# A change to a kernel

A Trainium2 kernel in raw Bass. Each change is traced through the code before it is run; then its result is given, and at the end why.

## The inputs

From the reference program:

~~~python
D_MODEL = 2048
BATCH = 1
SEQ = 256
DEPTH = 1
CHUNK = 64
EPS = 1e-6
ATTN_HEADS = 16
ATTN_KV_HEADS = 2
ATTN_HEAD_DIM = 64
ATTN_GROUP = ATTN_HEADS // ATTN_KV_HEADS
ATTN_WIDTH = ATTN_HEADS * ATTN_HEAD_DIM
ATTN_KV_WIDTH = ATTN_KV_HEADS * ATTN_HEAD_DIM
WINDOW = 128
WINDOW_CHUNKS = WINDOW // CHUNK
HG_WIDTH = D_MODEL - ATTN_WIDTH
HG_EXPAND = 128
HG_HEADS = HG_WIDTH // HG_EXPAND
HG_KEY_DIM = HG_EXPAND
HG_VAL_DIM = HG_WIDTH // HG_HEADS
HG_KEY_WIDTH = HG_HEADS * HG_KEY_DIM
D_MIX = ATTN_WIDTH + HG_WIDTH
D_FF = 5632
CONV_WIDTH = 3
SPLIT_SIZES = (ATTN_WIDTH, ATTN_KV_WIDTH, ATTN_KV_WIDTH, HG_KEY_WIDTH, HG_KEY_WIDTH, HG_WIDTH, HG_WIDTH)
SPLIT_POINTS = tuple(int(s) for s in np.cumsum(SPLIT_SIZES)[:-1])
D_IN_PROJ = int(sum(SPLIT_SIZES))
kernel_name = "hybrid_swa_hgrn2_convffn"
_drawn_inputs = setup_inputs
def setup_inputs(seed: int = 0) -> dict:
    key = jax.random.key(seed)
    ks = jax.random.split(key, 16)
    nrm = jax.random.normal
    return {
        "x": nrm(ks[0], (BATCH, SEQ, D_MODEL), jnp.float32),
        "attn_norm": 1.0 + 0.02 * nrm(ks[1], (DEPTH, D_MODEL), jnp.float32),
        "w_in": nrm(ks[2], (DEPTH, D_MODEL, D_IN_PROJ), jnp.float32) * D_MODEL ** -0.5,
        "q_norm": 1.0 + 0.02 * nrm(ks[3], (DEPTH, ATTN_HEAD_DIM), jnp.float32),
        "k_norm": 1.0 + 0.02 * nrm(ks[4], (DEPTH, ATTN_HEAD_DIM), jnp.float32),
        "attn_sinks": 0.5 * nrm(ks[5], (DEPTH, ATTN_HEADS), jnp.float32),
        "hg_lb_logits": 0.5 * nrm(ks[6], (DEPTH + 1, HG_KEY_WIDTH), jnp.float32),
        "hg_norm": 1.0 + 0.02 * nrm(ks[7], (DEPTH, HG_VAL_DIM), jnp.float32),
        "w_out": nrm(ks[8], (DEPTH, D_MIX, D_MODEL), jnp.float32) * D_MIX ** -0.5,
        "ffn_norm": 1.0 + 0.02 * nrm(ks[9], (DEPTH, D_MODEL), jnp.float32),
        "w_ffn_up": nrm(ks[10], (DEPTH, D_MODEL, 2 * D_FF), jnp.float32) * D_MODEL ** -0.5,
        "ffn_conv_w": nrm(ks[11], (DEPTH, CONV_WIDTH, 2 * D_FF), jnp.float32) * CONV_WIDTH ** -0.5,
        "ffn_conv_b": 0.01 * nrm(ks[12], (DEPTH, 2 * D_FF), jnp.float32),
        "w_ffn_down": nrm(ks[13], (DEPTH, D_FF, D_MODEL), jnp.float32) * D_FF ** -0.5,
    }
def setup_inputs(seed=0):
    import zlib
    import numpy as np
    out = dict(_drawn_inputs(seed))
    spreads = {}
    factors = {'attn_norm': 3.967,
     'q_norm': 8.0,
     'k_norm': 8.0,
     'attn_sinks': 8.0,
     'hg_norm': 6.236,
     'ffn_norm': 11.593,
     'ffn_conv_b': 24.499}
    for name, (base, spread) in spreads.items():
        noise = np.random.default_rng([zlib.crc32(name.encode()), seed]).standard_normal(out[name].shape)
        drawn = base * np.exp(spread * noise) if base else spread * noise
        out[name] = __import__('jax').numpy.asarray(drawn.astype(out[name].dtype))
    for name, factor in factors.items():
        out[name] = (out[name] * factor).astype(out[name].dtype)
    return out
~~~

## The kernel

This version passes the check below. Parts that the changes do not touch are left out, as marked.

~~~python
import concourse.bass as bass
from concourse import mybir
from contextlib import ExitStack
F32 = mybir.dt.float32
F32R = mybir.dt.float32r
I32 = mybir.dt.int32
ACT = mybir.ActivationFunctionType
ALU = mybir.AluOpType
AX = mybir.AxisListType.X
P = 128
D_MODEL, SEQ, CHUNK = 2048, 256, 64
EPS = 1e-6
HEADS, KV_HEADS, HEAD_DIM = 16, 2, 64
HG_HEADS, HG_DIM = 8, 128
D_FF, CONV = 5632, 3
KT = D_MODEL // P
KT_FF = D_FF // P
TT = SEQ // P
RING = 4
HALF_UNIT = 512
FREE = 1
BANK_PAIRS = 2
GC = 256
GT = 512
# ... lines 25 to 37 left out
UP_GROUPS = D_FF // GC
OUT_GROUPS = D_MODEL // GT
COLUMN_TILES = [slice(0, HALF), slice(HALF, P)]
NARROW_TILES = [slice(k, k + NARROW) for k in range(0, P, NARROW)]
CHUNKS = KT // 4
Q_F0 = 1 + Q_GROUPS
QUADS_OUT = KT // 8
# ... lines 45 to 51 stand in the diff
KEYS = 2 * P
PENALTIES = 12
FAR = -1e34
ROW = P * 4
EXP_MAX = 2.0 ** 62
FORGET_MIN = 2.0 ** -63
def hybrid_layer(nc, x, attn_norm, w_in, q_norm, k_norm, sinks, lb_logits, hg_norm, w_out,
                 ffn_norm, w_up, conv_w, conv_b, w_down, out):
    ctx = ExitStack()
    with ctx:
        def sb(name, shape, dt=F32):
            return ctx.enter_context(nc.sbuf_tensor(name, shape, dt))
        def sem(name):
            return ctx.enter_context(nc.semaphore(name))
        def align_next(name):
            start = nc.sbuf_base + -nc.sbuf_base % 32
            if start % ROW:
                sb(name, [P, (-start % ROW) // 4])
# ... lines 70 to 75 stand in the diff
        ident = sb("ident", [P, P])
        head_mean = sb("head_mean", [P, P])
        all_mean = sb("all_mean", [P, P])
        neg_sink = sb("neg_sink", [P, HEADS])
        sink = sb("sink", [P, HEADS])
        eps = sb("eps", [P, 1])
        rows = sb("rows", [P, 1 + 1 + CONV, P])
        N_SMALL = 2 * HG_HEADS + 3 + 2 * KT
# ... lines 84 to 104 left out
        def region(name, size):
            align_next("ahead_of_" + name)
            sb(name, [P, size // 4])
            return [nc.sbuf_base - size, nc.sbuf_base]
        def sb_at(place, name, shape, dt=F32):
            size = 4
            for n in shape[1:]:
                size *= n
            start = place[0]
            place[0] += size
            place[0] += -place[0] % ROW
            assert place[0] <= place[1], name
            return nc.alloc_sbuf_tensor_at(name, shape, dt, offset=start)
        small = region("small_region", 8448)
        place = list(small)
# ... lines 120 to 123 left out
        place = list(small)
        U = sb_at(place, "U", [P, 2, SEQ + 2])
        C = sb_at(place, "C", [P, 2, 2, SEQ])
        large = region("large_region", KT_FF * 2 * SEQ * 4)
        place = list(large)
# ... lines 129 to 150 left out
        place = list(setup_place)
        apart = sb_at(place, "apart", [P, KEYS])
        place = [large[0] + KT // 2 * 2 * SEQ * 4, large[0] + KT * 2 * SEQ * 4]
        kz = sb_at(place, "kz", [P, KV_HEADS * 2, SEQ])
        vt = sb_at(place, "vt", [P, 3, P])
        QN = sb_at(place, "QN", [P, 2, SEQ])
        PR = sb_at(place, "PR", [P, 4, KEYS])
        top = sb_at(place, "top", [P, 4, TT])
        place = list(setup_place)
        PT = sb_at(place, "PT", [P, 2, 2, 2, 2, P])
        exp_sink = sb("exp_sink", [P, 2, TT, 4])
        den = sb("den", [P, 2, TT, 4])
        place = list(shared)
# ... lines 164 to 169 stand in the diff
        units_split = sem("units_split")
        units_used = sem("units_used")
        groups_evacuated = sem("groups_evacuated")
        x_loaded = [sem(f"x_loaded{t}") for t in range(TT)]
        second_gains_loaded = sem("second_gains_loaded")
        gains_loaded, small_loaded, conv_loaded = sem("gains_loaded"), sem("small_loaded"), sem("conv_loaded")
        ident_made, banks_cleared, mean_cleared, all_mean_made = (
            sem("ident_made"), sem("banks_cleared"), sem("mean_cleared"), sem("all_mean_made"))
        pool_done, masks_made, cols_made, params_made = (
            sem("pool_done"), sem("masks_made"), sem("cols_made"), sem("params_made"))
        setup_step, mask_step, dist_made = sem("setup_step"), sem("mask_step"), sem("dist_made")
        param_step, param_exp = sem("param_step"), sem("param_exp")
        rows_transposed, xk_cleared = sem("rows_transposed"), sem("xk_cleared")
        w_in_taken = sem("w_in_taken")
        half_hi, half_split = sem("half_hi"), sem("half_split")
        penalties_made, q_eps_from = sem("penalties_made"), sem("q_eps_from")
        x_squared, x_summed, x_rms, x_rs, row_spread, row_made = (
            sem("x_squared"), sem("x_summed"), sem("x_rms"), sem("x_rs"),
            sem("row_spread"), sem("row_made"))
        x_transposed, h_hi, h_lo, u_summed = (
            sem("x_transposed"), sem("h_hi"), sem("h_lo"), sem("u_summed"))
        att_squared, att_mean, att_ln, att_rs, k_normed = (
            sem("att_squared"), sem("att_mean"), sem("att_ln"), sem("att_rs"), sem("k_normed"))
        kz_made, v_transposed, vt_made = (
            sem("kz_made"), sem("v_transposed"), sem("vt_made"))
        scores_made, biased, max_made, top_made = (
            sem("scores_made"), sem("biased"), sem("max_made"), sem("top_made"))
        exp_made, p_transposed, pt_made, pv_made = (
            sem("exp_made"), sem("p_transposed"), sem("pt_made"), sem("pv_made"))
        sink_made, den_summed, den_inverted, p_scaled = (
            sem("sink_made"), sem("den_summed"), sem("den_inverted"), sem("p_scaled"))
        att_hi, att_lo = sem("att_hi"), sem("att_lo")
        sg_clamped, sg_exp, sg_ln, sg_made = (
            sem("sg_clamped"), sem("sg_exp"), sem("sg_ln"), sem("sg_made"))
        forget_scaled, forget_made, log_made, k_made, sum_made = (
            sem("forget_scaled"), sem("forget_made"), sem("log_made"), sem("k_made"), sem("sum_made"))
        exponents_made, decays_made, silu_q, q_scaled, silu_g = (
            sem("exponents_made"), sem("decays_made"), sem("silu_q"), sem("q_scaled"), sem("silu_g"))
        centre_made = sem("centre_made")
        halves_copied, halves_added = sem("halves_copied"), sem("halves_added")
        v_made, levels_made, st_written, st_turn, st_made, negated = (
            sem("v_made"), sem("levels_made"), sem("st_written"), sem("st_turn"), sem("st_made"),
            sem("negated"))
        o_made, o_squared, o_ln, o_rs = sem("o_made"), sem("o_squared"), sem("o_ln"), sem("o_rs")
        o_gated, o_turned, hg_hi, hg_lo = sem("o_gated"), sem("o_turned"), sem("hg_hi"), sem("hg_lo")
# ... lines 215 to 222 stand in the diff
        w_out_v = w_out.rearrange("(k p) n -> p k n", p=P)
        w_up_v = w_up.rearrange("(k p) n -> p k n", p=P)
        w_down_v = w_down.rearrange("(k p) n -> p k n", p=P)
        x_v = x.rearrange("(t p) n -> p t n", p=P)
        out_v = out.rearrange("(t p) n -> p t n", p=P)
        def pair_of(group):
            b = 2 * ((group + 1) % BANK_PAIRS)
            return bank[b], bank[b + 1]
        bank_x = [bank[4], bank[5], bank[6], bank[7], bank[1], bank[2], bank[3], bank[4]]
        X_BANKS = 7
        bank_rows = bank[5]
        bank_s, bank_p = bank[2:4], bank[4:6]
        low_banks, high_banks = [bank[0], bank[6]], [bank[1], bank[7]]
# ... lines 236 to 243 left out
        bank_scores = [bank[2:4], bank[4:6]]
        bank_o = bank[4]
        IG_QUADS = [Q_F0 + 4 * j + c for j in range(PAIRS) for c in (2, 3)]
        OF_I, OF_G = slice(0, GC), slice(GC, 2 * GC)
        CROSS, WITHIN = slice(P, 2 * P), 2 * P
        def loads_until(quad):
            if isinstance(quad, int):
                return quad + 1 + sum(q <= quad for q in IG_QUADS)
# ... lines 252 to 257 stand in the diff
        block = ctx.enter_context(nc.Block())
        @block.sync
        def _(sp):
            def load_unit(quad, i, view, row, rows_n, col, cols_n):
                sp.wait_ge(units_split, quad * RING + i + 1)
                sp.dma_start(raw[:, i, :].rearrange("p (k n) -> p k n", k=rows_n),
                             view[:, row:row + rows_n, bass.ds(col, cols_n)]).then_inc(loaded[i], 16)
            def load_channels(quad, view, col):
                for i in range(RING):
                    load_unit(quad, i, view, 4 * i, 4, col, GC)
            for t in range(TT):
                sp.dma_start(xt[:, t, :], x_v[:, t, :]).then_inc(x_loaded[t], 16)
# ... lines 270 to 272 left out
            for i in range(2):
                c = slice(i * HEAD_DIM, (i + 1) * HEAD_DIM)
                sp.dma_start(rows[Q_GAIN:Q_GAIN + 1, 0, c], q_norm).then_inc(small_loaded, 16)
                sp.dma_start(rows[K_GAIN:K_GAIN + 1, 0, c], k_norm).then_inc(small_loaded, 16)
            sp.dma_start(rows[HG_GAIN:HG_GAIN + 1, 0, :], hg_norm).then_inc(small_loaded, 16)
# ... lines 278 to 283 left out
            sp.dma_start(sink[:, :], sinks.broadcast_to([P, HEADS])).then_inc(conv_loaded, 16)
            with sp.Fori(0, Q_GROUPS) as g:
                load_channels(g + 1, w_in_v, g * GC + COL_Q)
            def load_i_and_g(quad, j):
                for u in range(2 * RING):
                    q, i = quad + u // RING, u % RING
                    sp.wait_ge(units_split, q * RING + i + 1)
                    for k in range(2):
                        sp.dma_start(raw[:, i, k * GT:(k + 1) * GT].rearrange("p (a n) -> p a n", a=2),
                                     w_ig_v[:, 2 * u + k, :, bass.ds(j * GC, GC)]).then_inc(loaded[i], 16)
            load_channels(Q_F0, w_in_v, COL_HF)
            load_channels(Q_F0 + 1, w_in_v, COL_HQ)
            with sp.Fori(0, PAIRS - 1) as j:
                load_i_and_g(j * 4 + Q_F0 + 2, j)
                load_channels(j * 4 + Q_F0 + 4, w_in_v, j * GC + COL_HF + GC)
                load_channels(j * 4 + Q_F0 + 5, w_in_v, j * GC + COL_HQ + GC)
            load_i_and_g(Q_OUT - 2, PAIRS - 1)
            with sp.Fori(0, OUT_GROUPS) as n:
                for c in range(QUADS_OUT):
                    for i in range(RING):
                        load_unit(n * QUADS_OUT + Q_OUT + c, i, w_out_v, 8 * c + 2 * i, 2, n * GT, GT)
# ... lines 305 to 315 stand in the diff
            pool.sem_inc(units_used, RING)
            pool.sem_inc(groups_evacuated, BANK_PAIRS)
            for s in (st_made, ab_made):
                pool.sem_inc(s, FREE)
            pool.memset(ident[:, :], 0.0).then_inc(setup_step, 1)
            pool.wait_ge(setup_step, 1)
            pool.affine_select(out=ident[:, :], in_=ident[:, :], compare_op=ALU.not_equal, fill=1.0,
# ... lines 323 to 359 left out
        def _(act):
# ... lines 361 to 365 left out
            def make_hi(quad, i):
                act.wait_ge(loaded[i], loads_until(quad) * 16)
                act.wait_ge(units_used, quad * RING + i + 1)
                act.copy(w_hi[:, i, :], raw[:, i, :]).then_inc(units_hi, 1)
# ... lines 370 to 394 left out
            act.wait_ge(loaded[0], loads_until(0) * 16)
            act.copy(w_hi[:, 0, 0:HALF_UNIT], raw[:, 0, 0:HALF_UNIT]).then_inc(half_hi, 1)
            act.copy(w_hi[:, 0, HALF_UNIT:], raw[:, 0, HALF_UNIT:]).then_inc(units_hi, 1)
# ... lines 398 to 418 left out
            def spread_row(n):
                act.wait_ge(row_spread, n + 1)
                act.copy(x_rms_row[:, :], bank[6][:, 0:SEQ]).then_inc(row_made, 1)
# ... lines 422 to 441 left out
            act.copy(vt[:, :, :].rearrange("p t c -> p (t c)"), bank_p[0][:, 0:3 * P]).then_inc(vt_made, 1)
            make_hi(2, 1)
            make_hi(2, 2)
            def copy_halves(quad, n, banks):
                act.wait_ge(units_used, (quad + 2) * RING)
# ... lines 447 to 452 left out
                for b in range(2):
                    act.copy(RS[:, b * SEQ:(b + 1) * SEQ], banks[b][:, SEQ:2 * SEQ]).then_inc(halves_copied, 1)
# ... lines 455 to 498 left out
            def sigmoid_exp(taken, src):
                act.wait_ge(w_in_taken, taken)
                act.activation(SG[:, :], src, ACT.Exp, scale=-1.0).then_inc(sg_exp, 1)
# ... lines 502 to 511 left out
            def q_slot(j, quad, attention_ends=False):
# ... lines 513 to 518 left out
                for h in range(2):
                    act.activation(FE[:, h, :], SG[:, h * SEQ:(h + 1) * SEQ], ACT.Identity,
                                   scale=one_lb[:, bass.ds(j * 2 + h, 1)],
                                   bias=lb[:, bass.ds(j * 2 + h, 1)]).then_inc(forget_scaled, 1)
# ... lines 523 to 555 left out
            def f_slot_of_next(j, quad, last=False):
                act.wait_ge(units_used, (quad + 1) * RING)
# ... lines 558 to 593 left out
            def second_norm(n):
                act.wait_ge(groups_evacuated, G_OUT + n + 1 + BANK_PAIRS)
# ... lines 596 to 620 left out
            def last_tap(n, ab, g):
                act.wait_ge(groups_evacuated, n + BANK_PAIRS + G_UP + 1)
                for c in range(2):
                    col = g * 2 + ab * (N_CONV // 2) + c
                    act.activation(C[:, ab, c, :], U[:, c, 2:SEQ + 2], ACT.Identity,
                                   scale=cols[:, bass.ds(col + conv_col(2), 1)],
                                   bias=cols[:, bass.ds(col + C_BIAS, 1)]).then_inc(tap2, 1)
# ... lines 628 to 637 left out
            def b_work(g, quad):
# ... lines 639 to 641 left out
                make_hi(quad, 2)
                act.wait_ge(ab_made, g + 1 + FREE)
                act.copy(gated[:, bass.ds(g * 2, 2), 0:SEQ], C[:, 1, :, :]).then_inc(gated_hi, 1)
                make_hi(quad, 3)
            with act.Fori(0, UP_GROUPS - 1) as g:
                a_work(g, g * 2 + Q_UP + 2)
# ... lines 648 to 668 stand in the diff
                dve.wait_ge(units_hi, quad * RING + i + 1)
                dve.tensor_tensor(w_lo[:, i, :], raw[:, i, :], w_hi[:, i, :].bitcast(F32), ALU.subtract)\
                    .then_inc(units_split, 1)
            def evacuate(group, n, units, dst):
                dve.wait_ge(units_used, units + RING)
                b0, b1 = pair_of(group)
                dve.tensor_reduce(dst[:, 0, :], b0[:, :].rearrange("p (h t) -> p t h", h=2), AX, ALU.add)
                dve.tensor_reduce(dst[:, 1, :], b1[:, :].rearrange("p (h t) -> p t h", h=2), AX, ALU.add)\
                    .then_inc(u_summed, 1)
                dve.wait_ge(u_summed, n + 1)
                dve.tensor_tensor(dst, dst, x_rms_row[:, :].rearrange("p (c t) -> p c t", c=1)
                                  .broadcast_to([P, 2, SEQ]), ALU.mult).then_inc(groups_evacuated, 1)
# ... lines 681 to 700 left out
            def take(quad, src, dst):
                dve.wait_ge(units_used, (quad + 2) * RING)
# ... lines 703 to 705 left out
            def take_halves(n, banks, dst):
                add_halves(n, banks, dst).then_inc(halves_added, 1)
# ... lines 708 to 726 left out
            dve.tensor_copy(cols[:, 0:KT], bank[0][:, 0:KT]).then_inc(cols_made, 1)
# ... lines 728 to 730 left out
            dve.tensor_tensor(w_lo[:, 0, 0:HALF_UNIT], raw[:, 0, 0:HALF_UNIT], w_hi[:, 0, 0:HALF_UNIT].bitcast(F32),
                              ALU.subtract).then_inc(half_split, 1)
            dve.wait_ge(units_hi, 1)
            dve.tensor_tensor(w_lo[:, 0, HALF_UNIT:], raw[:, 0, HALF_UNIT:], w_hi[:, 0, HALF_UNIT:].bitcast(F32),
                              ALU.subtract).then_inc(units_split, 1)
# ... lines 736 to 742 left out
            first, second = slice(0, CHUNK), slice(CHUNK, P)
            later = apart[first, P:KEYS]
            dve.tensor_scalar(later, far[first], float(CHUNK), None, ALU.add).then_inc(dist_made, 1)
# ... lines 746 to 750 left out
            dve.memset(dist[first, CHUNK:P], FAR).then_inc(dist_made, 1)
# ... lines 752 to 758 left out
            dve.tensor_reduce(ss[:, :], ss_part[:, :, 0:2], AX, ALU.add).then_inc(q_eps_from, 1)
            dve.wait_ge(q_eps_from, 1)
            dve.tensor_scalar(q_eps[:, :], ss[:, :], EPS / D_MODEL, EPS * EPS, ALU.mult, ALU.add).then_inc(x_summed, 1)
# ... lines 762 to 769 left out
            dve.tensor_tensor(lb_t[:, 2, :], l1, lb_t[:, 0, :], ALU.subtract).then_inc(param_step, 1)
            dve.wait_ge(param_exp, 1)
            dve.tensor_tensor(lb_t[:, 3, :], lb_t[:, 1, :], lb_t[:, 2, :], ALU.add).then_inc(param_step, 1)
# ... lines 773 to 777 left out
            dve.tensor_scalar(one_lb[:, :], lb[:, :], -1.0, 1.0, ALU.mult, ALU.add).then_inc(params_made, 1)
# ... lines 779 to 797 left out
            def bias_and_max(g, pair):
                first = g * 4 + 2 * pair
# ... lines 800 to 813 left out
                dve.wait_ge(biased, first + 2)
                if g:
                    dve.wait_ge(sink_made, first - 2)
# ... lines 817 to 892 left out
            def q_slot(j, quad, attention_ends=False):
# ... lines 894 to 929 left out
                dve.scalar_tensor_tensor(QB[:, :].rearrange("p (n w) -> p n w", w=BLOCK), in_blocks, 2.0,
                                         centre.broadcast_to([P, 2 * SEQ // BLOCK, BLOCK]),
                                         ALU.mult, ALU.subtract).then_inc(exponents_made, 1)
# ... lines 933 to 955 left out
            def gather_scores(j, h):
# ... lines 957 to 966 left out
                for l, w in enumerate(MASKED_LEVELS):
# ... lines 968 to 970 left out
                    dve.sem_inc(st_turn, 1)
# ... lines 972 to 977 left out
                dve.sem_inc(st_turn, 1)
# ... lines 979 to 1019 left out
            def add_to_x(group, units, n):
                dve.wait_ge(units_used, units + RING)
                c = bass.ds(n * GT, GT)
                for t in range(TT):
                    last = dve.tensor_tensor(xt[:, t, c], xt[:, t, c], pair_of(group)[t][:, :], ALU.add)
                last.then_inc(groups_evacuated, 1)
# ... lines 1026 to 1042 left out
            dve.wait_ge(x_squared, 2 * TT + TT * OUT_GROUPS)
            dve.tensor_reduce(ss[:, :], ss_part[:, :, :], AX, ALU.add).then_inc(x_summed, 1)
# ... lines 1045 to 1047 left out
            def taps(n, ab, g, quad):
                dst = U[:, :, 2:SEQ + 2]
                evacuate(G_UP + ab, n, (n + Q_UP + 1) * RING, dst)
                make_lo(quad, 0)
                for tap, before, after in ((1, tap2, tap1), (0, tap1, tap0)):
                    for c in range(2):
                        col = g * 2 + ab * (N_CONV // 2) + c + conv_col(tap)
                        dve.wait_ge(before, n * 2 + c + 1)
                        dve.scalar_tensor_tensor(C[:, ab, c, :], U[:, c, tap:tap + SEQ],
                                                 cols[:, bass.ds(col, 1)], C[:, ab, c, :],
                                                 ALU.mult, ALU.add).then_inc(after, 1)
# ... lines 1059 to 1063 left out
            def b_work(g, quad):
# ... lines 1065 to 1072 left out
                dve.tensor_tensor(gated[:, bass.ds(g * 2, 2), SEQ:2 * SEQ], C[:, 1, :, :],
                                  gated[:, bass.ds(g * 2, 2), 0:SEQ].bitcast(F32), ALU.subtract)\
                    .then_inc(gated_lo, 1)
                make_lo(quad, 3)
            with dve.Fori(0, UP_GROUPS - 1) as g:
                a_work(g, g * 2 + Q_UP + 2)
# ... lines 1079 to 1098 stand in the diff
                return pe.transpose(dst, src, ident[0:n, 0:n])
            def keep_busy(times):
                for _ in range(times):
                    pe.matmul(bank[7][:, 0:P], all_mean[:, :], all_mean[:, :], start=True, stop=True)
            def turn_x(n, t):
                for i in range(2):
                    last = transpose(bank_x[n][:, i * SEQ + t * P:i * SEQ + (t + 1) * P],
                                     xt[:, t, (2 * n + i) * P:(2 * n + i + 1) * P])
                if t == TT - 1:
                    last.then_inc(x_transposed, 1)
            def second_norm(n):
                pe.wait_ge(groups_evacuated, G_OUT + n + 1 + BANK_PAIRS)
# ... lines 1111 to 1117 left out
            def unit_channels(quad, i, banks, in_the_middle=None):
                pe.wait_ge(units_split, quad * RING + i + 1 + RING)
# ... lines 1120 to 1141 left out
                last.then_inc(units_used, 1)
            def k_tile_w_in(i, tile, k, dst):
                x_hi, x_lo = hs[:, tile, 0:SEQ], hs[:, tile, SEQ:2 * SEQ]
                for b in range(2):
                    c = slice(k * GC + b * P, k * GC + (b + 1) * P)
                    o = dst[:, b * SEQ:(b + 1) * SEQ]
                    pe.matmul(o, w_hi[:, i, c], x_hi, start=(tile == 0 and b == 0), stop=False,
                              skip_group_check=True)
                    pe.matmul(o, w_hi[:, i, c], x_lo, start=False, stop=False, skip_group_check=True)
                    last = pe.matmul(o, w_lo[:, i, c], x_hi, start=False, stop=(tile == KT - 1),
                                     skip_group_check=True)
                return last
            def unit_w_in(quad, i, dst):
                pe.wait_ge(units_split, quad * RING + i + 1 + RING)
# ... lines 1156 to 1162 stand in the diff
                    for k in range(2):
                        hi, lo = w_hi[:, i, k * GT:(k + 1) * GT], w_lo[:, i, k * GT:(k + 1) * GT]
                        x_hi = src[:, k0 + k, t * P:(t + 1) * P]
                        x_lo = src[:, k0 + k, SEQ + t * P:SEQ + (t + 1) * P]
# ... lines 1167 to 1174 stand in the diff
            pe.wait_ge(ident_made, 1)
            pe.wait_ge(banks_cleared, 1)
            pe.wait_ge(gains_loaded, 16)
            transpose(bank[0][:, 0:KT], rows[0:KT, 0, :], KT).then_inc(rows_transposed, 1)
            keep_busy(3)
            pe.wait_ge(x_loaded[0], 16)
# ... lines 1181 to 1185 left out
            def first_unit(i):
                for k in range(4):
                    if k == 0:
# ... lines 1189 to 1191 left out
                        else:
                            pe.wait_ge(units_split, i + 1 + RING)
                    if k == 2:
                        pe.wait_ge(h_lo, 2 * i + 2)
                        if i == 0:
                            pe.wait_ge(units_split, 1 + RING)
                    last = k_tile_w_in(i, 4 * i + k, k, bank[0])
                last.then_inc(units_used, 1)
# ... lines 1200 to 1287 left out
            def attention(g, quad):
                dst = banks_att[quad]
# ... lines 1290 to 1307 left out
            def unit_i_and_g(quad, i, j, u):
                pe.wait_ge(units_split, quad * RING + i + 1 + RING)
                for t in range(TT):
                    for k in range(2):
                        hi, lo = w_hi[:, i, k * GT:(k + 1) * GT], w_lo[:, i, k * GT:(k + 1) * GT]
                        x_hi = hs[:, 2 * u + k, t * P:(t + 1) * P]
                        x_lo = hs[:, 2 * u + k, SEQ + t * P:SEQ + (t + 1) * P]
# ... lines 1315 to 1318 left out
                last.then_inc(units_used, 1)
# ... lines 1320 to 1413 left out
            for n in range(OUT_GROUPS):
                pe.wait_ge(groups_evacuated, G_OUT + n + 1)
                for u in range(KT // 2):
                    if n == 0 and 2 * u >= KT // 2:
                        pe.wait_ge(hg_lo, u - KT // 4 + 1)
# ... lines 1419 to 1425 left out
            def turn_last():
                second_norm(OUT_GROUPS - 1)
            pe.wait_ge(groups_evacuated, G_UP + 1)
            for i in range(RING):
                pe.wait_ge(h_lo, (CHUNKS + i + 1) * TT)
                unit_channels(Q_UP, i, pair_of(G_UP), turn_last if i == 1 else None)
            pe.wait_ge(groups_evacuated, G_UP + 2)
            for i in range(RING):
                unit_channels(Q_UP + 1, i, pair_of(G_UP + 1))
                if i == 0:
                    spread_rms(1)
            with pe.Fori(1, UP_GROUPS) as g:
                for ab in range(2):
# ... lines 1439 to 1453 stand in the diff
def kernel(**inputs):
    import numpy as _np
    import concourse.bacc as _bacc
    from concourse import mybir as _mybir
    from concourse.bass_utils import run_bass_kernel_spmd as _run
    nc = _bacc.Bacc("TRN2", target_bir_lowering=False, num_devices=1)
# ... lines 1460 to 1471 left out
~~~

## The check

Each version is built for the chip and then run in the instruction-level simulator with its race detector on. The run must end, and the outputs must be finite and agree with the reference within bounds. A version can fail by a data race, a semaphore race, a deadlock, NaN or inf, wrong values, a read of memory that it has not written, or a refusal by the build. The simulator fills memory that was never written with NaN and refuses most reads of bytes that still belong to an earlier tile. The race detector takes semaphore waits and drains, with what follows from them, as order. Queue order serves between TensorE's matmuls and transposes, except in the row-tile case below; on another engine it does not order a compute instruction's write after an earlier compute instruction's read, whatever the distance. It also counts as data races, when nothing orders them, two engines on one PSUM bank and 32-partition quadrant, reads included; two matmuls from different row tiles of one tiling mode into one bank and quadrant; and two Pool instructions in which different Q7 cores both read or both write the same 16 partitions, the cores being counted from each operand's start partition. A wait on an engine's compute instruction covers its earlier compute instructions. Most reads of SBUF or PSUM bytes last written under another tensor's name are refused, padding included.

## Change 1, to the kernel above

~~~diff
--- before.py
+++ after.py
@@ -45,7 +45,10 @@
 Q_OUT = Q_F0 + 4 * PAIRS
 Q_UP = Q_OUT + QUADS_OUT * OUT_GROUPS
 Q_DOWN = Q_UP + 2 * UP_GROUPS
-DOWN_UNITS = KT_FF // 2
+QUADRUPLES = KT_FF // 2
+COLUMN_PAIRS = OUT_GROUPS // 2
+SEVEN_PRODUCTS = list(range(6, 20, 2))
+SEVENS = len(SEVEN_PRODUCTS)
 G_OUT = 0
 G_UP = G_OUT + OUT_GROUPS
 G_DOWN = G_UP + 2 * UP_GROUPS
@@ -70,6 +73,7 @@
         align_next("ahead_of_tiles")
         xt = sb("xt", [P, TT, D_MODEL])
         hs = sb("hs", [P, KT, 2 * SEQ], F32R)
+        hs_region = [nc.sbuf_base - KT * 2 * SEQ * 4, nc.sbuf_base]
         raw = sb("raw", [P, RING, 1024])
         w_hi = sb("w_hi", [P, RING, 1024], F32R)
         w_lo = sb("w_lo", [P, RING, 1024], F32R)
@@ -164,6 +168,23 @@
         squares = sb_at(place, "squares", [P, TT, D_MODEL])
         place = list(large)
         gated = sb_at(place, "gated", [P, KT_FF, 2 * SEQ], F32R)
+        place = list(small)
+        t_hi = sb_at(place, "t_hi", [P, 4, GT], F32R)
+        place = list(small)
+        whole = sb_at(place, "whole", [P, 2, 4, P])
+        sums = sb_at(place, "sums", [P, 2, 4, P])
+        place = list(hs_region)
+        s_hi = sb_at(place, "s_hi", [P, SEVENS, 4, P], F32R)
+        s_lo = sb_at(place, "s_lo", [P, SEVENS, 4, P], F32R)
+        t13_place = list(place)
+        t13 = sb_at(place, "t13", [P, 2, GT])
+        t13_lo = sb_at(t13_place, "t13_lo", [P, 2, GT], F32R)
+        t24_place = region("t24_region", 2 * GT * 4)
+        place = list(t24_place)
+        t24 = sb_at(place, "t24", [P, 2, GT])
+        place = list(t24_place)
+        t24_lo = sb_at(place, "t24_lo", [P, 2, GT], F32R)
+        partial = rows[:, 0:4, :].rearrange("p a b -> p (a b)")
         bank = [ctx.enter_context(nc.psum_tensor(f"bank{i}", [P, 512], F32)) for i in range(8)]
         loaded = [sem(f"loaded{i}") for i in range(RING)]
         units_hi = sem("units_hi")
@@ -215,8 +236,15 @@
         u_cleared, tap2, tap1, tap0 = sem("u_cleared"), sem("tap2"), sem("tap1"), sem("tap0")
         silu_a, ab_made, gated_hi, gated_lo = (
             sem("silu_a"), sem("ab_made"), sem("gated_hi"), sem("gated_lo"))
-        first_tile_done = sem("first_tile_done")
-        last_added = sem("last_added")
+        summed_step, s_made, s_rounded, s_split = (
+            sem("summed_step"), sem("s_made"), sem("s_rounded"), sem("s_split"))
+        plain_hi, plain_split, t2_made, t4_made = (
+            sem("plain_hi"), sem("plain_split"), sem("t2_made"), sem("t4_made"))
+        t13_made, t13_hi, t24_hi, t13_split, t24_split, t_used = (
+            sem("t13_made"), sem("t13_hi"), sem("t24_hi"), sem("t13_split"), sem("t24_split"), sem("t_used"))
+        partial_copied, partial_step, q5_added, merged = (
+            sem("partial_copied"), sem("partial_step"), sem("q5_added"), sem("merged"))
+        bank_done, out_added = sem("bank_done"), sem("out_added")
         stored = sem("stored")
         w_in_v = w_in.rearrange("(k p) n -> p k n", p=P)
         w_ig_v = w_in[:, COL_HI:COL_HG + HG_HEADS * HG_DIM].rearrange("(k p) (a n) -> p k a n", p=P, a=2)
@@ -252,6 +280,26 @@
             return quad + 1 + len(IG_QUADS)
         def level_columns(l):
             return l // 4, (l % 4) * P
+        def is_seven(kp):
+            return kp in SEVEN_PRODUCTS
+        def seven_of(pair, kp):
+            return pair * SEVENS + SEVEN_PRODUCTS.index(kp)
+        def first_unit_of(pair, kp):
+            return Q_DOWN * RING + 2 * (pair * QUADRUPLES + kp)
+        sums_of = [[bank[4], bank[5], bank[6], bank[7]], [bank[0], bank[1], bank[2], bank[3]]]
+        def bank_c(pair, t, b):
+            return sums_of[pair][2 * t + b]
+        def bank_p1(pair):
+            return sums_of[1 - pair][0]
+        def bank_q5(pair):
+            return sums_of[1 - pair][1]
+        def bank_p6(pair):
+            return sums_of[1 - pair][2]
+        def bank_p7(pair):
+            return sums_of[1 - pair][3]
+        def out_columns(pair, b):
+            return slice((2 * pair + b) * GT, (2 * pair + b + 1) * GT)
+        LAST_BANKS = [(b, t) for b in range(2) for t in range(TT)]
         def halves(ap, width):
             v = ap.rearrange("p (n two w) -> p n two w", two=2, w=width)
             return v[:, :, 0, :], v[:, :, 1, :]
@@ -305,11 +353,11 @@
             with sp.Fori(0, UP_GROUPS) as g:
                 load_channels(g * 2 + Q_UP, w_up_v, g * GC)
                 load_channels(g * 2 + Q_UP + 1, w_up_v, g * GC + D_FF)
-            with sp.Fori(0, OUT_GROUPS // 2) as m:
-                for v in range(2 * DOWN_UNITS):
-                    n, u = divmod(v, DOWN_UNITS)
-                    load_unit(m * (2 * DOWN_UNITS // RING) + Q_DOWN + v // RING, v % RING,
-                              w_down_v, 2 * u, 2, m * (2 * GT) + n * GT, GT)
+            for pair in range(COLUMN_PAIRS):
+                for kp in range(QUADRUPLES):
+                    for r in range(2):
+                        unit = first_unit_of(pair, kp) + r
+                        load_unit(unit // RING, unit % RING, w_down_v, 2 * kp + r, 1, pair * 2 * GT, 2 * GT)
         @block.gpsimd
         def _(pool):
             pool.sem_inc(units_split, RING)
@@ -648,21 +696,56 @@
                 b_work(g, g * 2 + Q_UP + 3)
             a_work(UP_GROUPS - 1, Q_DOWN)
             b_work(UP_GROUPS - 1, Q_DOWN + 1)
-            def store(n):
-                act.wait_ge(groups_evacuated, n + BANK_PAIRS + G_DOWN + 1)
-                act.dma_start(out_v[:, :, bass.ds(n * GT, GT)], xt[:, :, bass.ds(n * GT, GT)])\
-                    .then_inc(stored, 16)
-            for n in range(OUT_GROUPS):
-                for u in range(n * DOWN_UNITS, (n + 1) * DOWN_UNITS):
-                    if u >= 2 * RING:
-                        make_hi(Q_DOWN + u // RING, u % RING)
-                    if n and u == n * DOWN_UNITS + 2 * RING:
-                        store(n - 1)
-            c = slice((OUT_GROUPS - 1) * GT, OUT_GROUPS * GT)
-            for t in range(TT):
-                act.wait_ge(last_added, t + 1)
+            def hi_of_four(pair, kp):
+                for r in range(2):
+                    unit = first_unit_of(pair, kp) + r
+                    make_hi(unit // RING, unit % RING)
+            def hi_of_sums(c):
+                act.wait_ge(s_made, c + 1)
+                n = min(2, SEVENS - 2 * c)
+                act.copy(s_hi[:, 2 * c:2 * c + n, :, :], sums[:, 0:n, :, :]).then_inc(s_rounded, 1)
+            def hi_of_plain(pair, kp):
+                unit, s = first_unit_of(pair, kp), seven_of(pair, kp)
+                i = unit % RING
+                act.wait_ge(loaded[i], loads_until(unit // RING) * 16)
+                act.wait_ge(loaded[i + 1], loads_until(unit // RING) * 16)
+                act.wait_ge(units_used, unit + 2)
+                act.copy(w_hi[:, i:i + 2, :].rearrange("p k n -> p (k n)")[:, GT:4 * GT],
+                         raw[:, i:i + 2, :].rearrange("p k n -> p (k n)")[:, GT:4 * GT]).then_inc(plain_hi, 1)
+            def hi_of_summed(pair, kp):
+                s = seven_of(pair, kp)
+                act.wait_ge(t13_made, s + 1)
+                act.copy(t_hi[:, 0:2, :], t13[:, :, :]).then_inc(t13_hi, 1)
+                act.wait_ge(t4_made, s + 1)
+                act.copy(t_hi[:, 2:4, :], t24[:, :, :]).then_inc(t24_hi, 1)
+            def copy_partial(pair):
+                act.wait_ge(t_used, (pair + 1) * SEVENS)
+                act.copy(partial, bank_p1(pair)[:, :]).then_inc(partial_copied, 1)
+            def hi_of(pair, kp):
+                if is_seven(kp):
+                    hi_of_plain(pair, kp)
+                    hi_of_summed(pair, kp)
+                else:
+                    hi_of_four(pair, kp)
+            for pair in range(COLUMN_PAIRS):
+                for kp in range(QUADRUPLES):
+                    if pair == 0 and kp < 4:
+                        if kp:
+                            hi_of_sums(kp - 1)
+                        continue
+                    hi_of(pair, kp)
+                    if pair == 0 and kp == 4:
+                        hi_of_sums(3)
+                    if kp == QUADRUPLES - 2:
+                        copy_partial(pair)
+                    if pair == 1 and kp == 2:
+                        act.wait_ge(out_added, 4)
+                        act.dma_start(out_v[:, :, 0:2 * GT], xt[:, :, 0:2 * GT]).then_inc(stored, 16)
+            for n, (b, t) in enumerate(LAST_BANKS):
+                c = out_columns(1, b)
+                act.wait_ge(out_added, 4 + n + 1)
                 act.dma_start(out_v[:, t, c], xt[:, t, c]).then_inc(stored, 16)
-            act.wait_ge(stored, 16 * (OUT_GROUPS - 1 + TT))
+            act.wait_ge(stored, 16 * (1 + len(LAST_BANKS)))
         @block.vector
         def _(dve):
             def make_lo(quad, i):
@@ -1079,20 +1162,111 @@
                 b_work(g, g * 2 + Q_UP + 3)
             a_work(UP_GROUPS - 1, Q_DOWN)
             b_work(UP_GROUPS - 1, Q_DOWN + 1)
-            for n in range(OUT_GROUPS):
-                for u in range(n * DOWN_UNITS, (n + 1) * DOWN_UNITS):
-                    if u >= 2 * RING:
-                        make_lo(Q_DOWN + u // RING, u % RING)
-                    if n and u == n * DOWN_UNITS + RING - 1:
-                        add_to_x(G_DOWN + n - 1, Q_DOWN * RING + n * DOWN_UNITS, n - 1)
-            c = slice((OUT_GROUPS - 1) * GT, OUT_GROUPS * GT)
-            for t in range(TT):
-                if t == 0:
-                    dve.wait_ge(first_tile_done, OUT_GROUPS)
+            def lo_of_four(pair, kp):
+                for r in range(2):
+                    unit = first_unit_of(pair, kp) + r
+                    make_lo(unit // RING, unit % RING)
+            def sums_of_activations(c):
+                n = min(2, SEVENS - 2 * c)
+                first = 2 * SEVEN_PRODUCTS[2 * c]
+                of_pairs = gated[:, first:first + 4 * n, :].bitcast(F32).rearrange("p (a k) n -> p a k n", k=4)
+                blocks = whole[:, 0:n, :, :]
+                if c:
+                    dve.wait_ge(s_rounded, c)
+                dve.wait_ge(gated_lo, UP_GROUPS)
+                dve.tensor_tensor(blocks.rearrange("p a (k t) m -> p a k (t m)", k=2),
+                                  of_pairs[:, :, 0:2, 0:SEQ], of_pairs[:, :, 0:2, SEQ:2 * SEQ], ALU.add)\
+                    .then_inc(summed_step, 1)
+                dve.wait_ge(summed_step, 3 * c + 1)
+                dve.tensor_tensor(sums[:, 0:n, 0:2, :], blocks[:, :, 0:2, :],
+                                  blocks.rearrange("p a (k t) m -> p a k t m", k=2)[:, :, :, 1, :], ALU.subtract)\
+                    .then_inc(summed_step, 1)
+                dve.wait_ge(summed_step, 3 * c + 2)
+                dve.tensor_tensor(sums[:, 0:n, 2, :], sums[:, 0:n, 1, :], blocks[:, :, 0, :], ALU.subtract)\
+                    .then_inc(summed_step, 1)
+                dve.wait_ge(summed_step, 3 * c + 3)
+                dve.tensor_tensor(sums[:, 0:n, 3, :], sums[:, 0:n, 2, :], blocks[:, :, 2, :], ALU.add)\
+                    .then_inc(s_made, 1)
+            def lo_of_sums(c):
+                n = min(2, SEVENS - 2 * c)
+                dve.wait_ge(s_rounded, c + 1)
+                dve.tensor_tensor(s_lo[:, 2 * c:2 * c + n, :, :], sums[:, 0:n, :, :],
+                                  s_hi[:, 2 * c:2 * c + n, :, :].bitcast(F32), ALU.subtract).then_inc(s_split, 1)
+            def lo_of_seven(pair, kp):
+                unit, s = first_unit_of(pair, kp), seven_of(pair, kp)
+                i = unit % RING
+                quadruple = raw[:, i:i + 2, :].rearrange("p k n -> p (k n)").rearrange("p (b n) -> p b n", b=4)
+                plain = slice(GT, 4 * GT)
+                dve.wait_ge(plain_hi, s + 1)
+                dve.tensor_tensor(w_lo[:, i:i + 2, :].rearrange("p k n -> p (k n)")[:, plain],
+                                  raw[:, i:i + 2, :].rearrange("p k n -> p (k n)")[:, plain],
+                                  w_hi[:, i:i + 2, :].rearrange("p k n -> p (k n)")[:, plain].bitcast(F32),
+                                  ALU.subtract).then_inc(plain_split, 1)
+                dve.wait_ge(loaded[i], loads_until(unit // RING) * 16)
+                dve.wait_ge(loaded[i + 1], loads_until(unit // RING) * 16)
+                dve.wait_ge(t_used, s)
+                dve.tensor_tensor(t13[:, :, :], quadruple[:, 1:3, :],
+                                  quadruple[:, 0:1, :].broadcast_to([P, 2, GT]), ALU.add).then_inc(t13_made, 1)
+                dve.wait_ge(t13_made, s + 1)
+                dve.sem_inc(units_split, 1)
+                dve.tensor_tensor(t24[:, 0, :], t13[:, 0, :], quadruple[:, 2, :], ALU.add).then_inc(t2_made, 1)
+                dve.wait_ge(t2_made, s + 1)
+                dve.tensor_tensor(t24[:, 1, :], t24[:, 0, :], quadruple[:, 3, :], ALU.add).then_inc(t4_made, 1)
+                dve.wait_ge(t13_hi, s + 1)
+                dve.tensor_tensor(t13_lo[:, :, :], t13[:, :, :], t_hi[:, 0:2, :].bitcast(F32), ALU.subtract)\
+                    .then_inc(t13_split, 1)
+                dve.wait_ge(t4_made, s + 1)
+                dve.sem_inc(units_split, 1)
+                dve.wait_ge(t24_hi, s + 1)
+                dve.tensor_tensor(t24_lo[:, :, :], t24[:, :, :], t_hi[:, 2:4, :].bitcast(F32), ALU.subtract)\
+                    .then_inc(t24_split, 1)
+            def lo_of(pair, kp):
+                if is_seven(kp):
+                    lo_of_seven(pair, kp)
                 else:
-                    dve.wait_ge(units_used, Q_DOWN * RING + OUT_GROUPS * DOWN_UNITS + RING)
-                dve.tensor_tensor(xt[:, t, c], xt[:, t, c], pair_of(G_DOWN + OUT_GROUPS - 1)[t][:, :], ALU.add)\
-                    .then_inc(last_added, 1)
+                    lo_of_four(pair, kp)
+            def merge(pair):
+                c0, c1 = out_columns(pair, 0), out_columns(pair, 1)
+                dve.wait_ge(t_used, (pair + 1) * SEVENS)
+                dve.tensor_tensor(xt[:, 0, c1], xt[:, 0, c1], bank_p1(pair)[:, :], ALU.add)
+                dve.tensor_tensor(xt[:, 0, c0], xt[:, 0, c0], bank_q5(pair)[:, :], ALU.add).then_inc(q5_added, 1)
+                dve.wait_ge(partial_copied, pair + 1)
+                dve.tensor_tensor(partial, partial, bank_p6(pair)[:, :], ALU.add).then_inc(partial_step, 1)
+                dve.tensor_tensor(xt[:, 1, c0], xt[:, 1, c0], bank_q5(pair)[:, :], ALU.add).then_inc(q5_added, 1)
+                dve.wait_ge(partial_step, pair * 2 + 1)
+                dve.wait_ge(q5_added, pair * 2 + 1)
+                dve.tensor_tensor(xt[:, 0, c0], xt[:, 0, c0], partial, ALU.subtract)
+                dve.tensor_tensor(partial, partial, bank_p7(pair)[:, :], ALU.add).then_inc(partial_step, 1)
+                dve.wait_ge(partial_step, pair * 2 + 2)
+                dve.wait_ge(q5_added, pair * 2 + 2)
+                dve.tensor_tensor(xt[:, 1, c1], xt[:, 1, c1], partial, ALU.add)
+                dve.tensor_tensor(xt[:, 1, c0], xt[:, 1, c0], partial, ALU.subtract).then_inc(merged, 1)
+            def add_last(pair):
+                dve.wait_ge(merged, pair + 1)
+                for n, (b, t) in enumerate(LAST_BANKS):
+                    c = out_columns(pair, b)
+                    if n < len(LAST_BANKS) - 1:
+                        dve.wait_ge(bank_done, pair * (len(LAST_BANKS) - 1) + n + 1)
+                    else:
+                        dve.wait_ge(units_used, first_unit_of(pair, QUADRUPLES - 1) + 2 + RING)
+                    dve.tensor_tensor(xt[:, t, c], xt[:, t, c], bank_c(pair, t, b)[:, :], ALU.add)\
+                        .then_inc(out_added, 1)
+            for pair in range(COLUMN_PAIRS):
+                for kp in range(QUADRUPLES):
+                    if pair == 0 and kp < 4:
+                        if kp:
+                            sums_of_activations(kp - 1)
+                            lo_of_sums(kp - 1)
+                        continue
+                    lo_of(pair, kp)
+                    if pair == 0 and kp == 4:
+                        sums_of_activations(3)
+                        lo_of_sums(3)
+                    if kp == QUADRUPLES - 2:
+                        merge(pair)
+                    if pair == 1 and kp == 0:
+                        add_last(0)
+            add_last(1)
         @block.tensor
         def _(pe):
             def transpose(dst, src, n=P):
@@ -1156,7 +1330,7 @@
                 for k in range(4):
                     last = k_tile_w_in(i, 4 * i + k, k, dst)
                 last.then_inc(units_used, 1)
-            def unit_tokens(quad, i, group, src, k0, k_all, signal_first_tile=False):
+            def unit_tokens(quad, i, group, src, k0, k_all):
                 pe.wait_ge(units_split, quad * RING + i + 1 + RING)
                 banks = pair_of(group)
                 for t in range(TT):
@@ -1167,8 +1341,6 @@
                         pe.matmul(banks[t][:, :], x_hi, hi, start=(k0 + k == 0), stop=False)
                         pe.matmul(banks[t][:, :], x_hi, lo, start=False, stop=False)
                         last = pe.matmul(banks[t][:, :], x_lo, hi, start=False, stop=(k0 + k == k_all - 1))
-                    if t == 0 and signal_first_tile:
-                        last.then_inc(first_tile_done, 1)
                 last.then_inc(units_used, 1)
             pe.wait_ge(all_mean_made, 1)
             keep_busy(10)
@@ -1439,15 +1611,59 @@
                     pe.wait_ge(groups_evacuated, g * 2 + ab + G_UP + 1)
                     for i in range(RING):
                         unit_channels(g * 2 + ab + Q_UP, i, pair_of(G_UP + ab))
-            with pe.Fori(0, OUT_GROUPS // 2) as m:
-                for v in range(2 * DOWN_UNITS):
-                    n, u = divmod(v, DOWN_UNITS)
-                    if u == 0:
-                        pe.wait_ge(groups_evacuated, m * 2 + n + G_DOWN + 1)
-                    if v == DOWN_UNITS - 1:
+            def three(dst, x_hi, x_lo, hi, lo, start, stop):
+                pe.matmul(dst[:, :], x_hi, hi, start=start, stop=False)
+                pe.matmul(dst[:, :], x_hi, lo, start=False, stop=False)
+                return pe.matmul(dst[:, :], x_lo, hi, start=False, stop=stop)
+            def of_gated(tile, t):
+                return (gated[:, tile, t * P:(t + 1) * P], gated[:, tile, SEQ + t * P:SEQ + (t + 1) * P])
+            def four(pair, kp):
+                for r in range(2):
+                    unit = first_unit_of(pair, kp) + r
+                    i = unit % RING
+                    pe.wait_ge(units_split, unit + 1 + RING)
+                    for b in range(2):
+                        c = slice(b * GT, (b + 1) * GT)
+                        for t in range(TT):
+                            last = three(bank_c(pair, t, b), *of_gated(2 * kp + r, t), w_hi[:, i, c], w_lo[:, i, c],
+                                         kp == 0 and r == 0, kp == QUADRUPLES - 1 and r == 1)
+                            if kp == QUADRUPLES - 1 and r == 1 and (b, t) != LAST_BANKS[-1]:
+                                last.then_inc(bank_done, 1)
+                    last.then_inc(units_used, 1)
+            def seven(pair, kp):
+                unit, s = first_unit_of(pair, kp), seven_of(pair, kp)
+                i, n = unit % RING, SEVEN_PRODUCTS.index(kp)
+                c0, c1 = slice(0, GT), slice(GT, 2 * GT)
+                first, final = n == 0, n == SEVENS - 1
+                sum_3, sum_1, sum_2, minus_sum_4 = [(s_hi[:, n, m, :], s_lo[:, n, m, :]) for m in range(4)]
+                pe.wait_ge(plain_split, s + 1)
+                three(bank_p1(pair), *of_gated(2 * kp, 0), w_hi[:, i, c1], w_lo[:, i, c1], first, final)\
+                    .then_inc(units_used, 1)
+                three(bank_c(pair, 0, 1), *of_gated(2 * kp + 1, 0), w_hi[:, i + 1, c1], w_lo[:, i + 1, c1], False, False)
+                pe.wait_ge(s_split, n // 2 + 1)
+                three(bank_c(pair, 0, 0), *minus_sum_4, w_hi[:, i + 1, c0], w_lo[:, i + 1, c0], False, False)\
+                    .then_inc(units_used, 1)
+                pe.wait_ge(t13_split, s + 1)
+                three(bank_q5(pair), *sum_1, t_hi[:, 0, :], t13_lo[:, 0, :], first, final)
+                three(bank_p7(pair), *sum_3, t_hi[:, 1, :], t13_lo[:, 1, :], first, final)
+                pe.wait_ge(t24_split, s + 1)
+                three(bank_p6(pair), *sum_2, t_hi[:, 2, :], t24_lo[:, 0, :], first, final)
+                three(bank_c(pair, 1, 1), *of_gated(2 * kp + 1, 1), t_hi[:, 3, :], t24_lo[:, 1, :], False, False)\
+                    .then_inc(t_used, 1)
+            for pair in range(COLUMN_PAIRS):
+                for kp in range(QUADRUPLES):
+                    if pair == 0 and kp == SEVEN_PRODUCTS[0]:
+                        pe.wait_ge(groups_evacuated, G_DOWN + BANK_PAIRS)
+                    if pair == 0 and kp == QUADRUPLES - 1:
                         pe.wait_ge(gated_lo, UP_GROUPS)
-                    unit_tokens(m * (2 * DOWN_UNITS // RING) + Q_DOWN + v // RING, v % RING,
-                                G_DOWN + n, gated, 2 * u, KT_FF, signal_first_tile=(u == DOWN_UNITS - 1))
+                    if pair == 1 and kp == 0:
+                        pe.wait_ge(merged, 1)
+                    if pair == 1 and kp == SEVEN_PRODUCTS[0]:
+                        pe.wait_ge(out_added, 4)
+                    if is_seven(kp):
+                        seven(pair, kp)
+                    else:
+                        four(pair, kp)
 _INS = ["x", "attn_norm", "w_in", "q_norm", "k_norm", "attn_sinks", "hg_lb_logits", "hg_norm", "w_out",
         "ffn_norm", "w_ffn_up", "ffn_conv_w", "ffn_conv_b", "w_ffn_down"]
 _LAYER = {"w_in", "w_out", "w_ffn_up", "ffn_conv_w", "w_ffn_down"}
~~~

### Trace

1. Hunks in order.
 - Constants: `QUADRUPLES` = 22, `COLUMN_PAIRS` = 2, `SEVEN_PRODUCTS` = 6, 8, ..., 18, so `SEVENS` = 7.
 - `hs_region`: the 32768 bytes of `hs`.
 - New tensors: `t_hi`, `whole`, `sums` in `small`; `s_hi`, `s_lo`, `t13`, `t13_lo` over `hs`; `t24`, `t24_lo` in a new 4096-byte region; `partial` over `rows`.
 - Semaphores: two removed, many added.
 - Helpers: `first_unit_of`, bank names; all eight banks used.
 - SP: unrolled loads of one K tile by 1024 columns.
 - ACT: `hi_of_four`, `hi_of_sums`, `hi_of_plain`, `hi_of_summed`, `copy_partial`, stores.
 - DVE: sums, splits, `merge`, `add_last`.
 - PE: `unit_tokens` loses its signal; `three`, `four`, `seven` added.

2. Algebra. `quadruple` blocks are B11, B12, B21, B22. `whole` blocks 0..3 are A11, A21, A12, A22, with the first index the token tile. `sums` are A11-A21, A21-A22, A21-A22-A11 and that plus A12. T values are B12+B11, B21+B11, T = B11+B12+B21, and T+B22. C00 = (A12+A21-A11-A22)B21 + (A21-A22)(B11+B12) - A11B12 - (A21-A22-A11)T = A11B11 + A12B21. C01 = A12B22 + P1 is right. C11 = A22(T+B22) + P1 + P6 + P7 = A21B12 + A22B22. C10 = Q5 - P1 - P6 - P7 = A21B11 + A22B21. The signs in `merge` are the right ones.

3. Space inside the aliases. `s_hi` and `s_lo` take 7*4*128*4 = 14336 bytes each, `t13` 4096: exactly 32768. `t_hi` is 8192, and `whole` plus `sums` 4096 each, within 8448. The new region adds 4096 bytes and at most 512 of alignment. Declarations among lines 84 to 104 are left out, so the total cannot be formed.

4. Does `whole` overwrite `U` and `C` too early? `dve.wait_ge(gated_lo, UP_GROUPS)` stands first. That last `gated_lo` instruction follows the ACT copy of `C`, ACT's last tap on `U` precedes that copy, and evacuation of the last group means PE is past its `hs` reads. So `s_hi` over `hs`, written after `s_made`, is ordered too.

5. `sums` reuse, c = 1. `lo_of_sums(0)` reads `sums`; the next write of `sums` waits `summed_step` >= 4, raised by a later DVE instruction, so it covers the read. The ACT read is covered by `s_rounded` >= 1. Steps per chunk are three, matching `3 * c + 1..3`. Then `t_hi` goes over `whole` and `sums` after `t13_made` >= 1, which DVE raises after `lo_of_sums(3)`. Both orders hold.

6. Banks, pair 0. `four` for kp 0..5 writes banks 4..7 with start at kp 0. The up phase's pairs are banks 0..3, and `seven` enters them after `groups_evacuated` >= `G_DOWN + BANK_PAIRS` (initial 2, plus every group through the up phase). The bank 6 read by ACT in `spread_row` precedes the evacuations that PE has waited for. No conflict.

7. Gated tiles. kp 0..20 read tiles up to 41, made before the DVE make_lo of `Q_DOWN`'s first unit; kp 21 reads 42 and 43 behind `pe.wait_ge(gated_lo, UP_GROUPS)`. Ordered.

8. `raw` release in `lo_of_seven`. Even kp gives i = 0. The first `dve.sem_inc(units_split, 1)` stands after `t13_made`, which covers the reads of block 0 and the plain split; `hi_of_plain` is covered by `plain_hi`. The second stands after `t4_made`, which covers blocks 2 and 3. So `units_split` gets its two counts per quadruple. PE raises `units_used` twice. In-place `t13_lo` over `t13` waits `t2_made` and `t13_hi`; the next `t13` waits `t_used` >= s.

9. Does the third unit counter, `units_hi`, also get two counts per seven-product quadruple? The producers printed are `make_hi`, `act.copy(w_hi[:, i, :], raw[:, i, :]).then_inc(units_hi, 1)`, and the second half of unit 0. `hi_of_plain` ends in `.then_inc(plain_hi, 1)`; `hi_of_summed` raises `t13_hi` and `t24_hi`. Nothing in `lo_of_seven` raises `units_hi`, and nothing in `seven` does. The consumer is unchanged: `dve.wait_ge(units_hi, quad * RING + i + 1)` in `make_lo`, an absolute unit number.

10. By hand, with N = `Q_DOWN * RING`. After all earlier units the count is N. Units for kp 0..5 go through `make_hi` (the first eight inside `a_work` and `b_work`): N+12. kp 6 (units N+12, N+13): ACT raises `plain_hi` to 1, `t13_hi` and `t24_hi` to 1; `units_hi` stays N+12. DVE runs `lo_of_seven(0, 6)` to its end, since its waits are all on value 1. kp 7: units N+14 and N+15. ACT's `make_hi` waits `loaded` and `units_used`; SP and PE can supply these, and the two copies bring `units_hi` to N+14. DVE's `make_lo` for unit N+14 waits for N+15.

11. Can ACT go on and supply the missing count? At kp 8 ACT runs `hi_of_plain`: it needs units N+16 and N+17 loaded and `units_used` >= N+18, meaning units through N+13 used, which kp 6 on PE provides. Loading N+16 needs `units_split` >= N+17 with the initial 4, that is 13 of the down units split; N+17 needs 14. Both were given by kp 6. Then `act.wait_ge(t13_made, s + 1)` with s = 1 asks for 2. Only DVE's `lo_of_seven(0, 8)` raises it to 2, and DVE is held at kp 7. The next `make_hi` is at kp 9, behind that wait. So DVE waits for ACT and ACT for DVE.

12. Could a left-out line hold a surplus of `units_hi`? The first use, `dve.wait_ge(units_hi, 1)`, protects the second half of unit 0, which fits a counter starting at 0 with one count per unit. The deficit also grows to 28 by the end of pair 1. PE meanwhile finishes `seven(0, 6)`, then waits in `four(0, 7)` for `units_split` >= N+19, with N+18 reached: held as well. The stores never occur.

13. Remaining places. `loads_until` with plain integers returns quad + 1 plus the eight `IG_QUADS`, which agrees with one DMA per down unit. The new ACT and DVE operands before the stop are SBUF tensors starting at partition 0, with matching shapes: the `whole` add is [128, n, 2, 256] on every side. `merge` and `add_last` are not reached.

14. The waits before kp 7 close without an unordered access, and the arithmetic is sound. The certain fault is the `units_hi` count: two short after kp 6, with a cycle between `make_lo` at kp 7 and `hi_of_summed` at kp 8. It does not depend on the schedule. The uncomputable space total remains a lesser risk. The forecast is a deadlock.

Verdict before the run: it deadlocks (chance of passing: 4 in 100).

### Result

The version deadlocked.

~~~text
DeadlockException: Deadlock detected!
simulate(): machine quiescent with 45 timeline(s) still parked — deadlock:
  core 0 I-1858: parked on SemWait { wait: SyncWait { sync_type: semaphore, id: 213, ant_name: Some("t13_made"), wait_mode: sem_ge_imm, wait_value: Some(2), wait_reg: None }, receive_overhead_ns: 8 }
  core 0 I-3404: parked on SemWait { wait: SyncWait { sync_type: semaphore, id: 104, ant_name: Some("units_hi"), wait_mode: sem_ge_imm, wait_value: Some(307), wait_reg: None }, receive_overhead_ns: 7 }
  core 0 I-593: parked on SemWait { wait: SyncWait { sync_type: semaphore, id: 105, ant_name: Some("units_split"), wait_mode: sem_ge_imm, wait_value: Some(311), wait_reg: None }, receive_overhead_ns: 0 }
  core 0 I-6770: parked on SemWait { wait: SyncWait { sync_type: semaphore, id: 105, ant_name: Some("units_split"), wait_mode: sem_ge_imm, wait_value: Some(311), wait_reg: None }, receive_overhead_ns: 29 }
[cut]
~~~

## Trying a fix

Steps 9 to 11 found it: `make_lo` parks on `units_hi` 307 and `hi_of_summed` on `t13_made` 2. `lo_of_seven` must supply two counts, after `plain_hi` and before `t13`. Separately, `merge` races on `bank_p1` with ACT and rewrites `partial` after an unwaited read.

~~~diff
--- before.py
+++ after.py
@@ -1199,4 +1199,5 @@
                 plain = slice(GT, 4 * GT)
                 dve.wait_ge(plain_hi, s + 1)
+                dve.sem_inc(units_hi, 2)
                 dve.tensor_tensor(w_lo[:, i:i + 2, :].rearrange("p k n -> p (k n)")[:, plain],
                                   raw[:, i:i + 2, :].rearrange("p k n -> p (k n)")[:, plain],
@@ -1229,14 +1230,15 @@
                 c0, c1 = out_columns(pair, 0), out_columns(pair, 1)
                 dve.wait_ge(t_used, (pair + 1) * SEVENS)
+                dve.wait_ge(partial_copied, pair + 1)
                 dve.tensor_tensor(xt[:, 0, c1], xt[:, 0, c1], bank_p1(pair)[:, :], ALU.add)
                 dve.tensor_tensor(xt[:, 0, c0], xt[:, 0, c0], bank_q5(pair)[:, :], ALU.add).then_inc(q5_added, 1)
-                dve.wait_ge(partial_copied, pair + 1)
                 dve.tensor_tensor(partial, partial, bank_p6(pair)[:, :], ALU.add).then_inc(partial_step, 1)
                 dve.tensor_tensor(xt[:, 1, c0], xt[:, 1, c0], bank_q5(pair)[:, :], ALU.add).then_inc(q5_added, 1)
-                dve.wait_ge(partial_step, pair * 2 + 1)
+                dve.wait_ge(partial_step, pair * 3 + 1)
                 dve.wait_ge(q5_added, pair * 2 + 1)
-                dve.tensor_tensor(xt[:, 0, c0], xt[:, 0, c0], partial, ALU.subtract)
+                dve.tensor_tensor(xt[:, 0, c0], xt[:, 0, c0], partial, ALU.subtract).then_inc(partial_step, 1)
+                dve.wait_ge(partial_step, pair * 3 + 2)
                 dve.tensor_tensor(partial, partial, bank_p7(pair)[:, :], ALU.add).then_inc(partial_step, 1)
-                dve.wait_ge(partial_step, pair * 2 + 2)
+                dve.wait_ge(partial_step, pair * 3 + 3)
                 dve.wait_ge(q5_added, pair * 2 + 2)
                 dve.tensor_tensor(xt[:, 1, c1], xt[:, 1, c1], partial, ALU.add)
~~~

DVE adds two to `units_hi` after `plain_hi`; ACT's next `make_hi` follows `t13_made`, so both engines' counts stay in order and kp 7 reaches 307. In `merge`, the DVE read of `bank_p1` now follows ACT's copy, and a third `partial_step` per pair separates the read of `partial` from its rewrite. The copy waits only on `t_used`, so no cycle arises. The main risk is a race or value error behind the deadlock. Chance of passing: 80 in 100.

The patched version passed the check.

The run confirms that `units_hi` now keeps pace and that `merge` runs to its end; the patched version was not run on a chip. The patch cures the fault. `merge` gives up overlap: its first two adds wait for `partial_copied`, and the second `partial` add waits for the subtract. No run tested the `merge` hunks alone. By the check's rule, though, queue order on this engine does not put a write after an earlier read; the third `partial_step` orders the second `partial` add after the subtract. The count could instead come from ACT, in `hi_of_plain`, if it is raised no earlier than that copy completes.

## Why change 1 failed

The rule comes from the code: `make_lo` waits for an absolute unit number, so `units_hi` must gain one count per weight unit. Before the change every down unit went through `make_hi`, which gave that count.

A chip would hang too: no instruction supplies the missing counts.

The `bank_p1` reads concern another fault, not reached in the failing version. The Trainium skill's PSUM page has two engines' reads of one bank and quadrant colliding when they come at the same time.

The trace in hindsight. The forecast of a deadlock was right. Steps 9 to 11 decided it.

Step 10 is false where it says of `lo_of_seven(0, 6)` that "its waits are all on value 1". `loaded[i]` is awaited at (76 + 1 + 8) * 16 = 1360 and `t_used` at 0. The outcome is unchanged.

Step 13 left `merge` as not reached and so missed the `bank_p1` pair and the rewrite of `partial` after an unwaited read; the patched version orders the first by `partial_copied` and the second by the third `partial_step`. Step 12's guess that no left-out line holds a surplus is settled by the message. Step 3's space doubt is settled by the build. Steps 4 and 7 rested partly on left-out lines of `a_work` and `b_work`.

To carry over. When a new path takes over units from a helper that raises a cumulative semaphore, check that it raises every such counter by the number of units it consumes, if later waits use absolute unit numbers. Check separately two engines released by waits on the same count onto the same PSUM bank and quadrant, reads included.
